# A change to a kernel

A Trainium2 kernel in Tile for eight cores. Each change is traced through the code before it is run; then its result is given, and at the end why.

## The inputs

From the reference program:

~~~python
D_MODEL = 2048
BATCH = 1
SEQ = 256
DEPTH = 2
N_A = DEPTH // 2
N_B = DEPTH - N_A
POOL_WINDOWS = (2, 4, 8, 16)
N_POOL_GROUPS = len(POOL_WINDOWS)
POOL_GROUP = D_MODEL // N_POOL_GROUPS
N_DIFF_HEADS = D_MODEL // 256
DIFF_HEAD_DIM = D_MODEL // N_DIFF_HEADS // 2
V_HEAD_DIM = 2 * DIFF_HEAD_DIM
ROT_DIM = DIFF_HEAD_DIM // 4
ROPE_THETA = 500000.0
Q_BLOCK = 128
D_FF = -(-8 * D_MODEL // (3 * 256)) * 256
EPS = 1e-6
kernel_name = "yoco_pool_diffattn_hybrid"
_drawn_inputs = setup_float32
def setup_float32(seed: int = 0) -> dict:
    key = jax.random.key(0)
    ks = jax.random.split(key, 20)
    f32 = jnp.float32
    D = D_MODEL
    def gain(k, shape):
        return 1.0 + 0.05 * jax.random.normal(k, shape, f32)
    return {
        "x": jax.random.normal(ks[0], (BATCH, SEQ, D), f32),
        "norm_mix_pre": gain(ks[1], (DEPTH, D)),
        "norm_mix_post": gain(ks[2], (DEPTH, D)),
        "norm_ffn_pre": gain(ks[3], (DEPTH, D)),
        "norm_ffn_post": gain(ks[4], (DEPTH, D)),
        "w_pool": jax.random.normal(ks[5], (N_A, N_POOL_GROUPS, POOL_GROUP, POOL_GROUP), f32) * POOL_GROUP ** -0.5,
        "pool_scale": 1.0 + 0.1 * jax.random.normal(ks[6], (N_A, D), f32),
        "kv_norm": gain(ks[7], (D,)),
        "w_kv": jax.random.normal(ks[8], (D, 2 * D), f32) * D ** -0.5,
        "w_q": jax.random.normal(ks[9], (N_B, D, D), f32) * D ** -0.5,
        "lambda_q1": 0.1 * jax.random.normal(ks[10], (N_B, DIFF_HEAD_DIM), f32),
        "lambda_k1": 0.1 * jax.random.normal(ks[11], (N_B, DIFF_HEAD_DIM), f32),
        "lambda_q2": 0.1 * jax.random.normal(ks[12], (N_B, DIFF_HEAD_DIM), f32),
        "lambda_k2": 0.1 * jax.random.normal(ks[13], (N_B, DIFF_HEAD_DIM), f32),
        "subln_gain": gain(ks[14], (N_B, V_HEAD_DIM)),
        "w_o": jax.random.normal(ks[15], (N_B, D, D), f32) * D ** -0.5,
        "w_ffn_gate": jax.random.normal(ks[16], (DEPTH, D, D_FF), f32) * D ** -0.5,
        "w_ffn_up": jax.random.normal(ks[17], (DEPTH, D, D_FF), f32) * D ** -0.5,
        "w_ffn_down": jax.random.normal(ks[18], (DEPTH, D_FF, D), f32) * D_FF ** -0.5,
    }
def setup_float32(seed=0):
    import zlib
    import numpy as np
    out = dict(_drawn_inputs(seed))
    spreads = {}
    factors = {}
    for name, (base, spread) in spreads.items():
        noise = np.random.default_rng([zlib.crc32(name.encode()), seed]).standard_normal(out[name].shape)
        drawn = base * np.exp(spread * noise) if base else spread * noise
        out[name] = __import__('jax').numpy.asarray(drawn.astype(out[name].dtype))
    for name, factor in factors.items():
        out[name] = (out[name] * factor).astype(out[name].dtype)
    return out
def setup_inputs():
    return {k: jnp.asarray(v).astype(jnp.bfloat16) for k, v in setup_float32(0).items()}
~~~

## The kernel

This version passes the check below. Parts that the changes do not touch are left out, as marked.

~~~python
import math
from contextlib import ExitStack
import ml_dtypes
import numpy as np
import concourse.bass as bass
from concourse import mybir
from concourse.replica_groups import CoreAddress, get_dma_mask_from_physical, logical_to_physical_core_id
BF = mybir.dt.bfloat16
F32 = mybir.dt.float32
I32 = mybir.dt.int32
AF = mybir.ActivationFunctionType
ALU = mybir.AluOpType
AX = mybir.AxisListType
D = 2048
S = 256
NC = 8
KC = 16
FF = 704
EPS = 1e-6
WINDOWS = (2, 4, 8, 16)
LAMBDA_INIT = 0.8 - 0.6 * math.exp(-0.3)
GROUPS = [list(range(8))]
def input_shard_spec():
    eight = ("core_a", "core_b", "hbm")
    return {
        "w_ffn_gate": (None, None, eight),
        "w_ffn_up": (None, None, eight),
        "w_ffn_down": (None, eight, None),
        "w_q": (None, None, eight),
        "w_o": (None, eight, None),
    }
# ... lines 32 to 65 left out
def _f32_consts():
    inv = 500000.0 ** (-np.arange(0, 32, 2, dtype=np.float64) / 32)
    ang = np.arange(S, dtype=np.float64)[None, :] * inv[:, None]
    cos = np.ones((128, S))
    sin = np.zeros((128, S))
    cos[0:16] = np.cos(ang)
    cos[16:32] = np.cos(ang)
    sin[0:16] = np.sin(ang)
    sin[16:32] = np.sin(ang)
    return np.concatenate([cos, sin], axis=1).astype(np.float32)
_ROUTES = {}
# ... lines 77 to 93 left out
class Order:
    def __init__(self):
        self.now = 0.0
        self.events = {}
        self.tasks = []
        self.free = {"g": [0, 1, 2, 3, 4, 5], "y": [0], "st": [0]}
    def add(self, prio, gen):
        self.tasks.append({"prio": prio, "at": 0.0, "event": None, "bank": None, "gen": gen, "give": None})
    def drive(self, gen):
        give = None
        while True:
            try:
                step = gen.send(give)
            except StopIteration:
                return
            give = self.free[step[1]].pop(0) if step[0] == "acq" else None
            if step[0] == "rel":
                self.free[step[1]].append(step[2])
            elif step[0] == "set":
                self.events[step[1]] = step[2]
            elif step[0] == "wait":
                return
    def ready(self, t):
        if t["event"] is not None:
            if t["event"] not in self.events:
                return False
            t["at"], t["event"] = max(t["at"], self.events[t["event"]]), None
        return t["bank"] is None or bool(self.free[t["bank"]])
    def run(self):
        while self.tasks:
            ready = [t for t in self.tasks if self.ready(t)]
            assert ready, [(t["event"], t["bank"]) for t in self.tasks]
            due = [t for t in ready if t["at"] <= self.now]
            if not due:
                self.now = min(t["at"] for t in ready)
                continue
            t = min(due, key=lambda t: t["prio"])
            if t["bank"] is not None:
                t["give"], t["bank"] = self.free[t["bank"]].pop(0), None
            give, t["give"] = t["give"], None
            try:
                step = t["gen"].send(give)
            except StopIteration:
                self.tasks.remove(t)
                continue
            if step[0] == "pe":
                self.now += step[1]
                t["at"] = self.now
            elif step[0] == "lat":
                t["at"] = self.now + step[1]
            elif step[0] == "set":
                self.events[step[1]] = self.now + step[2]
            elif step[0] == "acq":
                t["bank"] = step[1]
            elif step[0] == "rel":
                self.free[step[1]].append(step[2])
            else:
                t["event"] = step[1]
def kernel(tc, ins, outs):
# ... lines 153 to 157 left out
    with ExitStack() as st:
        const = st.enter_context(tc.sbuf_pool(name="const", bufs=1))
# ... lines 160 to 162 left out
        hb = [const.tile([128, 8, 256], BF, name=f"hb{h}") for h in range(2)]
        rin = [const.tile([128, 2048], BF, name=f"rin{h}") for h in range(2)]
# ... lines 165 to 174 left out
MM = 66
AG_PIECES = ((0, 4), (4, 8), (8, 16))
NSEM = 6 * len(AG_PIECES) + 6 * 4 + 2 + 14
SCALE = 128.0 ** -0.5
def v3(ap):
    return ap.rearrange("p (k t) -> p k t", t=16)
class Kernel:
    def __init__(self, tc, ins, outs, pid, const, wpool, work, psum, hb, rin, cc, sems, bfc_d, f32c_d, ptab_d):
        self.__dict__.update(locals())
        self.nc = tc.nc
        self.last_pe = None
        self.inc = 16
    def mm(self, out, lhsT, rhs, start, stop, **kw):
        self.last_pe = self.nc.tensor.matmul(out, lhsT=lhsT, rhs=rhs, start=start, stop=stop, **kw)
    def bank(self, cls):
        i = yield ("acq", cls)
        tag = f"{cls}{i}"
        return self.psum.tile([128, 512], F32, name=tag, tag=tag, bufs=1), ("rel", cls, i)
    def wt(self, shape, dt, name, tag=None, bufs=1):
        return self.work.tile(shape, dt, name=name, tag=tag or name, bufs=bufs)
    def rsqrt(self, out, ms, tmp, scale=1.0):
        p = ms.shape[0]
        self.nc.scalar.activation(tmp, ms, AF.Ln, bias=self.eps[0:p, :], scale=scale)
        self.nc.scalar.activation(out, tmp, AF.Exp, scale=-0.5)
    def load(self, out, in_, after=None):
        d = self.nc.sync.dma_start(out=out, in_=in_)
        if after is not None:
            self.tc.add_manual_dep(
                d.ins, after.ins.name,
                mybir.DependencyInfo(mybir.DependencyClass.Sync, mybir.DependencyReason.DATA), reason="paced load",
            )
        return d
# ... lines 207 to 219 left out
    def settle(self, keep):
        for entry in [e for e in self.sent[: len(self.sent) - keep] if e[1] == e[3]]:
            self.sent.remove(entry)
            local, n, srcs, _ = entry
            self.cc.wait_inc(local, n, acquire_for_writing=srcs, block_collective=True)
    def send_ag(self, h, hs, k0, k1, key):
        if k0 == 0:
            self.settle(1)
            self.sent.append([next(self.sems), 0, [hs[:]], 16 * len(AG_PIECES)])
            self.ag_entry = self.sent[-1]
        self.ag_entry[1] += 16
        sem = next(self.sems)
        a, b = 16 * k0, 16 * k1
        self.exchange(sem, self.ag_entry[0], lambda d: hs[:, a:b], lambda r: self.hb[h][:, r, a:b])
        self.pending[key] = (sem, self.hb[h][:, :, a:b])
    def send_a2a(self, h, src, c, key):
        if key[:-1] not in self.a2a:
            self.settle(1)
# ... lines 238 to 248 left out
    def arrive(self, key):
        sem, ap = self.pending.pop(key)
        self.cc.wait_inc(sem, 16, acquire=[ap])
    def setup(self):
        nc, const, wpool, ins, pid = self.nc, self.const, self.wpool, self.ins, self.pid
        self.pending, self.sent, self.a2a = {}, [], {}
        self.xo = const.tile([64, D], BF, name="xo")
        self.ptab = const.tile([64, 256], BF, name="ptab_s")
        nc.scalar.preload_act_table_set("natural_log_exp_and_others")
        sA = nc.s_assert_within(
            nc.sync.snap((pid > 0) * (pid * 16 - 16)), 0, 96,
            skip_runtime_bounds_check_because="pid is in 0..7, so the start is 0 or 16 * (pid - 1)",
        )
        self.load(self.xo[0:32, :], ins["x"][0, bass.ds(sA, 32), :])
        self.load(self.xo[32:64, :], ins["x"][0, bass.ds(pid * 16 + 112, 32), :])
        self.load(self.ptab[:], self.ptab_d[bass.ds(pid * 64, 64), :])
        g1t = const.tile([128, 128], BF, name="g1t")
        bfc = const.tile([128, 1552], BF, name="bfc_s")
        nc.scalar.dma_start(out=bfc[:, 0:144], in_=self.bfc_d[:, 0:144])
        for i, n in enumerate(["norm_mix_pre", "norm_mix_post", "norm_ffn_pre", "norm_ffn_post"]):
            nc.scalar.dma_start(out=g1t[32 * i : 32 * i + 32, :], in_=ins[n][:, :].rearrange("l (k p) -> (l k) p", p=128))
        g2t = const.tile([32, 128], BF, name="g2t")
        nc.gpsimd.dma_start(out=g2t[16:32, :], in_=ins["pool_scale"][0, :].rearrange("(k p) -> k p", p=128))
        nc.gpsimd.dma_start(out=g2t[0:16, :], in_=ins["kv_norm"][:].rearrange("(k p) -> k p", p=128))
        f32c = const.tile([128, 512], F32, name="f32c_s")
        gtok = const.tile([128, 256], BF, name="gtok")
# ... lines 275 to 279 left out
        for g in range(4):
            t = self.sm()
            self.load(t[:].rearrange("p (k n) -> p k n", k=4), ins["w_pool"][0, g, :, :].rearrange("(k p) n -> p k n", p=128))
            self.wp.append(t[:].rearrange("p (k n) -> p k n", k=4))
        self.gu = {0: [None] * 8, 1: [None] * 8}
        self.wd = {}
        self.wdz = const.tile([128, 2, 2048], BF, name="wdz")
        self.load_gu(0, 0)
        self.load_gu(0, 1)
        self.eps = const.tile([128, 1], F32, name="eps")
        self.ones = const.tile([128, 128], F32, name="ones")
        self.blk = const.tile([128, 128], F32, name="blk")
        self.acts = [const.tile([128, 6, 128], BF, name=f"act{h}") for h in range(2)]
        nc.vector.memset(self.eps[:], EPS)
        nc.vector.memset(self.ones[:], 1.0 / D)
        for a in self.acts:
            nc.gpsimd.memset(a[0:64, 0, :], 0.0)
        nc.gpsimd.memset(self.wdz[0:64, :, :], 0.0)
        ps = self.psum.tile([128, 512], F32, name="g5", tag="g5", bufs=1)
        self.mm(ps[:, 0:128], g1t[:], self.ident, True, True)
        self.mm(ps[:, 128:160], g2t[:], bfc[0:32, 0:32], True, True)
        self.G = const.tile([128, 160], F32, name="G")
        nc.vector.tensor_copy(self.G[:], ps[:, 0:160])
        self.xT = [const.tile([128, 256], F32, name=f"xT{h}") for h in range(2)]
        self.sxx = [const.tile([128, 16], F32, name=f"sxx{h}") for h in range(2)]
        self.xgp = [const.tile([128, 256], F32, name=f"xgp{h}") for h in range(2)]
    def setup_late(self):
        nc, const, ins = self.nc, self.const, self.ins
        nc.gpsimd.dma_start(out=self.bfc[:, 144:1552], in_=self.bfc_d[:, 144:1552])
        nc.gpsimd.dma_start(out=self.f32c[:], in_=self.f32c_d[:, :])
        for j in range(8):
            src = ins["norm_ffn_post"][1, 256 * j : 256 * j + 256].partition_broadcast(16)
            nc.gpsimd.dma_start(out=self.gtok[16 * j : 16 * j + 16, :], in_=src)
    def lambdas(self):
        nc, const, ins = self.nc, self.const, self.ins
        g3t = const.tile([6, 128], BF, name="g3t")
        nc.gpsimd.dma_start(out=g3t[0:2, :], in_=ins["subln_gain"][0, :].rearrange("(k p) -> k p", p=128))
        for i, n in enumerate(["lambda_q1", "lambda_k1", "lambda_q2", "lambda_k2"]):
            nc.gpsimd.dma_start(out=g3t[2 + i : 3 + i, :], in_=ins[n][:, :])
        yield ("lat", 0)
        ps, rel = yield from self.bank("g")
        self.mm(ps[:, 0:6], g3t[:], self.bfc[0:6, 0:6], True, True)
        G = const.tile([128, 6], F32, name="G3")
        nc.vector.tensor_copy(G[:], ps[:, 0:6])
        lp = const.tile([128, 2], F32, name="lp")
        lv = G[:, 2:6].rearrange("p (a b) -> p a b", b=2)
        nc.vector.tensor_tensor(lp[:].unsqueeze(2), lv[:, :, 0:1], lv[:, :, 1:2], ALU.mult)
        self.mm(ps[:, 8:10], self.ones[:], lp[:], True, True)
        le = const.tile([128, 2], F32, name="le")
        nc.scalar.activation(le[:], ps[:, 8:10], AF.Exp, scale=float(D))
        yield rel
        self.nlam = const.tile([128, 1], F32, name="nlam")
        nc.vector.tensor_tensor(self.nlam[:], le[:, 1:2], le[:, 0:1], ALU.subtract)
        nc.vector.tensor_scalar(self.nlam[:], self.nlam[:], -LAMBDA_INIT, None, ALU.add)
        self.subg = const.tile([128, 2], F32, name="subg")
        nc.vector.tensor_scalar(self.subg[:], G[:, 0:2], 1.0 - LAMBDA_INIT, None, ALU.mult)
        nc.vector.tensor_copy(self.blk[:], self.bfc[:, 400:528])
    def gain(self, vec, l=0):
        i = {"mix_pre": 0, "mix_post": 32, "ffn_pre": 64, "ffn_post": 96, "kv": 128, "pool": 144}[vec] + 16 * l
        return self.G[:, i : i + 16]
    def sm(self):
        return self.wpool.tile([128, 2048], BF, name="sm", tag="sm", bufs=8)
    def load_gu(self, l, kp, after=None):
        t = self.wpool.tile([128, 2, 1408], BF, name="gu", tag="gu", bufs=8)
        for i, n in enumerate(("w_ffn_gate", "w_ffn_up")):
            src = self.ins[n][l, 256 * kp : 256 * kp + 256, :].rearrange("(k p) n -> p k n", p=128)
            self.load(t[:, :, FF * i : FF * i + FF], src, after)
        self.gu[l][kp] = t
    def load_wd(self, l, c, after=None):
        t = self.wpool.tile([128, 5, 512], BF, name="wd", tag="wd", bufs=4)
        w = self.ins["w_ffn_down"][l, 64:704, 512 * c : 512 * c + 512]
        self.load(t[:], w.rearrange("(k p) n -> p k n", p=128), after)
        if c == 0:
            self.load(self.wdz[64:128, l, :], self.ins["w_ffn_down"][l, 0:64, :], after)
        self.wd[l, c] = t
    def loads(self):
        ins, pid = self.ins, self.pid
        q = ins["w_q"][0, :, :].rearrange("(k p) n -> p k n", p=128)
        k = ins["w_kv"][:, bass.ds(pid * 256, 256)].rearrange("(k p) n -> p k n", p=128)
        v = ins["w_kv"][:, bass.ds(pid * 256 + 2048, 256)].rearrange("(k p) n -> p k n", p=128)
        self.wqkv = {}
        for half in range(2):
            for n, src, g in (("q", q, self.gain("mix_pre", 1)), ("k", k, self.gain("kv")), ("v", v, self.gain("kv"))):
                t = self.sm()
                t3 = t[:].rearrange("p (k n) -> p k n", k=8)
                self.load(t3, src[:, 8 * half : 8 * half + 8, :], self.last_pe)
                self.wqkv[n, half] = (t3, g[:, 8 * half : 8 * half + 8])
                yield ("lat", 1800)
                yield ("set", "w%s%d" % (n, half), 2500)
        self.wo = []
        for i in range(2):
            t = self.sm()
            self.load(t[:], ins["w_o"][0, 128 * i : 128 * i + 128, :], self.last_pe)
            self.wo.append(t)
            yield ("lat", 2200)
        yield ("set", "wo", 2500)
        for kp in range(8):
            self.load_gu(1, kp, self.last_pe)
            yield ("set", "gu1_%d" % kp, 5000)
            yield ("lat", 3000)
        for c in range(4):
            self.load_wd(1, c, self.last_pe)
            yield ("set", "wd1_%d" % c, 5000)
            yield ("lat", 3000)
    def scale_weights(self):
        for half in range(2):
            for n in "qkv":
                yield ("wait", "w%s%d" % (n, half))
                t3, g = self.wqkv[n, half]
                for k in range(8):
                    self.nc.vector.tensor_scalar(t3[:, k, :], t3[:, k, :], g[:, k : k + 1], None, ALU.mult)
                    if k % 2:
                        yield ("lat", 300)
                yield ("set", "s%s%d" % (n, half), 100)
    def pool(self):
        nc, const, xo = self.nc, self.const, self.xo
        ssq = const.tile([64, 3], F32, name="ssq")
# ... lines 397 to 404 left out
        r0 = const.tile([64, 2], F32, name="r0")
# ... lines 406 to 408 left out
        mixT = const.tile([128, 16, 32], BF, name="mixT")
        sums = []
        for b in range(2):
            ps, rel = yield from self.bank("g")
            for kk in range(8):
                k = 8 * b + kk
                self.mm(ps[:, 64 * kk : 64 * kk + 64], xo[:, 128 * k : 128 * k + 128], pv[:, k // 4, :], True, True)
            pr = ps[:].rearrange("p (k c) -> p k c", k=8)
            nc.vector.tensor_tensor(
                mixT[:, 8 * b : 8 * b + 8, :], pr[:, :, 0:32],
                self.gain("mix_pre", 0)[:, 8 * b : 8 * b + 8].unsqueeze(2).to_broadcast([128, 8, 32]), ALU.mult,
            )
            for h in range(2):
                nc.scalar.copy(v3(self.xT[h][:])[:, 8 * b : 8 * b + 8, :], pr[:, :, 32 + 16 * h : 48 + 16 * h])
            yield rel
        for h in range(2):
            x3 = v3(self.xT[h][:])
            nc.vector.tensor_tensor(v3(self.xgp[h][:]), x3, self.gain("ffn_pre", 0).unsqueeze(2).to_broadcast([128, 16, 16]), ALU.mult)
            sq = self.wt([128, 16, 16], F32, "psq", bufs=2)
            nc.scalar.activation(sq[:], x3, AF.Square)
            rd = self.wt([128, 16], F32, "prd", bufs=2)
            nc.vector.tensor_reduce(rd[:], sq[:].rearrange("p k t -> p t k"), AX.X, ALU.add)
            sums.append(rd)
        self.yp = const.tile([128, 16, 32], F32, name="yp")
        ps, rel = yield from self.bank("g")
        for g in range(4):
            for f in range(4 * g, 4 * g + 4):
                for c4 in range(4):
                    self.mm(
                        ps[:, 32 * f : 32 * f + 32], self.wp[g][:, c4, 128 * (f % 4) : 128 * (f % 4) + 128],
                        mixT[:, 4 * g + c4, :], c4 == 0, c4 == 3,
                    )
            nc.vector.tensor_tensor(
                self.yp[:, 4 * g : 4 * g + 4, :], ps[:, 128 * g : 128 * g + 128].rearrange("p (k t) -> p k t", t=32),
                self.gain("pool")[:, 4 * g : 4 * g + 4].unsqueeze(2).to_broadcast([128, 4, 32]), ALU.mult,
            )
            if g == 0:
                p, prel = yield from self.bank("y")
                for h in range(2):
                    self.mm(p[:, 16 * h : 16 * h + 16], self.ones[:], sums[h][:], True, True)
                    nc.scalar.copy(self.sxx[h][:], p[:, 16 * h : 16 * h + 16])
                yield prel
            yield ("set", "yp%d" % g, 0)
            yield ("wait", "stop")
        yield rel
    def prep(self, h, g_pre):
        nc = self.nc
        x3 = v3(self.xT[h][:])
        sq = self.wt([128, 16, 16], F32, "psq", bufs=2)
        nc.scalar.activation(sq[:], x3, AF.Square)
        rd = self.wt([128, 16], F32, "prd", bufs=2)
        nc.vector.tensor_reduce(rd[:], sq[:].rearrange("p k t -> p t k"), AX.X, ALU.add)
        p, rel = yield from self.bank("y")
        self.mm(p[:, 0:16], self.ones[:], rd[:], True, True)
        nc.scalar.copy(self.sxx[h][:], p[:, 0:16])
        yield rel
        if g_pre is not None:
            nc.vector.tensor_tensor(v3(self.xgp[h][:]), x3, g_pre.unsqueeze(2).to_broadcast([128, 16, 16]), ALU.mult)
    def chain(self, h, key, g_post, g_pre, out_key, next_pre, pool=False):
        nc = self.nc
        x3 = v3(self.xT[h][:])
        S4 = self.wt([128, 3, 16, 16], F32, "S4%d" % h)
        yg = self.wt([128, 256], F32, "yg%d" % h)
        ygp = self.wt([128, 256], F32, "ygp%d" % h) if g_pre is not None else yg
        yg3, ygp3 = v3(yg[:]), v3(ygp[:])
        rd = self.wt([128, 4, 48], F32, "rd%d" % h)
        y = sb = None
        def stat(c, sb):
            self.mm(sb[:, 0:48], self.ones[:], rd[:, c, :], c == 0, c == 3)
        for c in range(4):
            ks = slice(4 * c, 4 * c + 4)
            if pool:
                yield ("wait", "yp%d" % c)
                yc = self.yp[:, ks, 16 * h : 16 * h + 16]
            else:
                yield ("wait", key + str(c))
                if y is None:
                    y, yrel = yield from self.bank("y")
                self.arrive(key + str(c))
                for k in range(4 * c, 4 * c + 4):
                    self.mm(y[:, 16 * k : 16 * k + 16], self.rin[h][:, 128 * k : 128 * k + 128], self.sel16, True, True)
                yc = v3(y[:, 0:256])[:, ks, :]
            if c:
                if sb is None:
                    sb, srel = yield from self.bank("g" if pool else "st")
                stat(c - 1, sb)
            yield ("pe", 140)
            def bc(g):
                return g[:, ks].unsqueeze(2).to_broadcast([128, 4, 16])
            nc.vector.tensor_tensor(yg3[:, ks, :], yc, bc(g_post), ALU.mult)
            nc.scalar.activation(S4[:, 0, ks, :], yc, AF.Square)
            nc.vector.tensor_tensor(S4[:, 2, ks, :], x3[:, ks, :], yg3[:, ks, :], ALU.mult)
            nc.scalar.activation(S4[:, 1, ks, :], yg3[:, ks, :], AF.Square)
            nc.vector.tensor_reduce(
                rd[:, c, :].rearrange("p (s t) -> p s t", s=3), S4[:, :, ks, :].rearrange("p s k t -> p s t k"), AX.X, ALU.add
            )
            if g_pre is not None:
                nc.vector.tensor_tensor(ygp3[:, ks, :], yg3[:, ks, :], bc(g_pre), ALU.mult)
        if y is not None:
            yield yrel
        yield ("lat", 1100)
        stat(3, sb)
        yield ("pe", 130)
        r1 = self.wt([128, 16], F32, "r1%d" % h)
        r2 = self.wt([128, 16], F32, "r2%d" % h)
        tmp = self.wt([128, 16], F32, "rtmp%d" % h)
        a = self.wt([128, 16], F32, "ra%d" % h)
        self.rsqrt(r1[:], sb[:, 0:16], tmp[:])
        nc.vector.tensor_tensor(a[:], sb[:, 16:32], r1[:], ALU.mult)
        nc.vector.scalar_tensor_tensor(a[:], sb[:, 32:48], 2.0, a[:], ALU.mult, ALU.add)
        nc.vector.tensor_tensor(a[:], a[:], r1[:], ALU.mult)
        nc.vector.tensor_tensor(a[:], a[:], self.sxx[h][:], ALU.add)
        self.rsqrt(r2[:], a[:], tmp[:])
        yield srel
        def bt(r, n=16):
            return r[:].unsqueeze(1).to_broadcast([128, n, 16])
        t = self.wt([128, 256], F32, "xn%d" % h)
        src = self.xgp[h] if g_pre is not None else self.xT[h]
        nc.vector.tensor_tensor(v3(t[:]), ygp3, bt(r1), ALU.mult)
        nc.vector.tensor_tensor(t[:], t[:], src[:], ALU.add)
        hs = self.wt([128, 256], BF, "hs", bufs=4)
        for i, (k0, k1) in enumerate(AG_PIECES):
            d = nc.vector.tensor_tensor(v3(hs[:])[:, k0:k1, :], v3(t[:])[:, k0:k1, :], bt(r2, k1 - k0), ALU.mult)
            self.last_hs = d
            self.send_ag(h, hs, k0, k1, out_key + str(i))
            yield ("set", out_key + str(i), (4600, 5800, 8200)[i])
        if pool:
            yield ("wait", "stop")
        yield ("lat", 1800)
        if g_pre is not None:
            nc.vector.tensor_tensor(yg3, yg3, bt(r1), ALU.mult)
            nc.vector.tensor_tensor(self.xT[h][:], self.xT[h][:], yg[:], ALU.add)
        else:
            nc.vector.tensor_copy(self.xT[h][:], t[:])
        yield ("set", "x_" + out_key, 400)
        if next_pre != "final":
            yield ("lat", 600)
            yield from self.prep(h, next_pre)
    BANKS = (
        (FF - 64, 0, 128, 256),
        (384, 512, FF + 64, FF + 192),
        (FF + 320, FF + 448, FF + 576),
    )
    def hview(self, h, k):
        return self.hb[h][:, :, 16 * k : 16 * k + 16]
    def gu_evac(self, h, bi, p, s):
        nc, a = self.nc, self.acts[h]
        p3 = p[:].rearrange("p (b t) -> p b t", t=128)
        lo, hi = slice(0, 64), slice(64, 128)
        if bi == 2:
            nc.vector.tensor_tensor(a[:, 3:6, :], s[:, 3:6, :], p3[:, 0:3, :], ALU.mult)
            return
        n = 4 if bi == 0 else 2
        e = self.wt([128, 4, 128], F32, "sig")
        e = e[:, 0:n, :]
        nc.scalar.activation(e, p3[:, 0:n, :], AF.Exp, scale=-1.0)
        nc.scalar.activation(e, e, AF.Ln, bias=1.0)
        nc.scalar.activation(e, e, AF.Exp, scale=-1.0)
        if bi == 0:
            nc.vector.tensor_tensor(s[lo, 1:4, :], p3[hi, 1:4, :], e[hi, 1:4, :], ALU.mult)
            nc.vector.tensor_tensor(s[hi, 0:3, :], p3[lo, 1:4, :], e[lo, 1:4, :], ALU.mult)
            nc.vector.tensor_tensor(s[hi, 5, :], p3[lo, 0, :], e[lo, 0, :], ALU.mult)
            nc.vector.tensor_tensor(a[hi, 0, :], s[hi, 0, :], p3[hi, 0, :], ALU.mult)
        else:
            nc.vector.tensor_tensor(s[lo, 4:6, :], p3[hi, 0:2, :], e[hi, 0:2, :], ALU.mult)
            nc.vector.tensor_tensor(s[hi, 3:5, :], p3[lo, 0:2, :], e[lo, 0:2, :], ALU.mult)
            nc.vector.tensor_tensor(a[:, 1:3, :], s[:, 1:3, :], p3[:, 2:4, :], ALU.mult)
    def gu_mm(self, l, h, p, bi, k, start, stop):
        t = self.gu[l][k // 2]
        for j, o in enumerate(self.BANKS[bi]):
            self.mm(
                p[:, 128 * j : 128 * j + 128], t[:, k % 2, o : o + 128], self.hview(h, k), start and j == 0, stop,
                skip_group_check=True,
            )
    def ffn(self, l, h, in_key, out_key, phases, bank_split=False):
        s = self.wt([128, 6, 128], F32, "silu%d" % h)
        banks, rels = [None] * 3, [None] * 3
        arrived = 0
        groups = [(0,), (1, 2)] if bank_split else [(0, 1, 2)]
        for grp in groups:
            for k0, k1 in phases:
                if grp[0] == 0:
                    for i, (a, b) in enumerate(AG_PIECES):
                        if i == arrived and a < k1:
                            yield ("wait", in_key + str(i))
                            self.arrive(in_key + str(i))
                            arrived += 1
                for kp in range(k0 // 2, k1 // 2):
                    yield ("wait", "gu%d_%d" % (l, kp))
                for bi in grp:
                    if banks[bi] is None:
                        banks[bi], rels[bi] = yield from self.bank("g")
                    n = len(self.BANKS[bi])
                    for j, o in enumerate(self.BANKS[bi]):
                        for k in range(k0, k1):
                            t = self.gu[l][k // 2]
                            self.mm(
                                banks[bi][:, 128 * j : 128 * j + 128], t[:, k % 2, o : o + 128], self.hview(h, k),
                                k == 0 and j == 0, k == 15, skip_group_check=True,
                            )
                        yield ("pe", (k1 - k0) * MM)
                    if k1 == 16:
                        self.gu_evac(h, bi, banks[bi], s)
                        yield rels[bi]
        yield ("lat", 900)
        for c in range(4):
            yield ("wait", "wd%d_%d" % (l, c))
            p, rel = yield from self.bank("g")
            for kc in range(6):
                w = self.wd[l, c][:, kc - 1, :] if kc else self.wdz[:, l, 512 * c : 512 * c + 512]
                self.mm(p[:], self.acts[h][:, kc, :], w, kc == 0, kc == 5)
                if kc % 2:
                    yield ("pe", 8 * MM)
            d = self.wt([128, 512], BF, "dnp", bufs=12)
            if c % 2:
                nc_op = self.nc.vector.tensor_copy(d[:], p[:])
            else:
                nc_op = self.nc.scalar.copy(d[:], p[:])
            yield rel
            self.send_a2a(h, d, c, out_key + str(c))
            yield ("set", out_key + str(c), 3800)
    def attention(self, h, in_key, out_key):
        nc = self.nc
        nk = h + 1
        yield ("wait", in_key + "0")
        p, prel = yield from self.bank("g")
        pvv, vrel = yield from self.bank("g")
        for i, (k0, k1) in enumerate(AG_PIECES):
            yield ("wait", in_key + str(i))
            self.arrive(in_key + str(i))
            for n, dst, o in (("q", p, 0), ("k", p, 256), ("v", pvv, 0)):
                if i in (0, 2):
                    yield ("wait", "s%s%d" % (n, k0 // 8))
                w = self.wqkv[n, k0 // 8][0]
                for j in range(2):
                    for k in range(k0, k1):
                        self.mm(
                            dst[:, o + 128 * j : o + 128 * j + 128], w[:, k % 8, 128 * j : 128 * j + 128], self.hview(h, k),
                            k == 0 and j == 0 and n != "k", k == 15, skip_group_check=True,
                        )
                    yield ("pe", (k1 - k0) * MM)
        qs = self.wt([128, 512], BF, "qs%d" % h)
        nc.scalar.copy(qs[:], p[:])
        vT = self.wt([128, 256], BF, "vT%d" % h)
        nc.vector.tensor_copy(vT[:], pvv[:, 0:256])
        yield ("lat", 800)
        pr, rrel = yield from self.bank("g")
        self.mm(pr[:], self.rot, qs[:], True, True)
        for j in range(2):
            self.mm(pvv[:, 256 + 128 * j : 384 + 128 * j], vT[:, 128 * j : 128 * j + 128], self.ident, True, True)
        yield ("pe", 8 * MM)
        t1 = self.wt([128, 4, 128], F32, "t1%d" % h)
        t2 = self.wt([128, 4, 128], F32, "t2%d" % h)
        cb = self.cosT[:, 128 * h : 128 * h + 128].unsqueeze(1).to_broadcast([128, 4, 128])
        sb = self.sinT[:, 128 * h : 128 * h + 128].unsqueeze(1).to_broadcast([128, 4, 128])
# ... lines 664 to 674 left out
        ps, rel = yield from self.bank("g")
# ... lines 676 to 700 left out
        pt, rel = yield from self.bank("g")
# ... lines 702 to 708 left out
        po, rel = yield from self.bank("g")
        for c in range(2):
            for b in range(nk):
# ... lines 712 to 714 left out
                )
        yield ("pe", 2 * nk * MM)
        oT = self.wt([128, 2, 128], BF, "oT%d" % h)
        for c in range(2):
# ... lines 719 to 721 left out
        yield rel
        yield ("lat", 600)
        pq, rel = yield from self.bank("g")
        for c in range(2):
            self.mm(pq[:, 0:1], osq[:, 128 * c : 128 * c + 128], self.ones[:, 0:1], c == 0, c == 1)
        yield ("pe", 300)
        ro = self.wt([128, 2], F32, "ro%d" % h)
        self.rsqrt(ro[:, 0:1], pq[:, 0:1], ro[:, 1:2], scale=float(D) / 256.0)
        yield rel
        yield ("wait", "wo")
        for c in range(4):
            pd, rel = yield from self.bank("g")
            for kc in range(2):
                self.mm(pd[:], oT[:, kc, :], self.wo[kc][:, 512 * c : 512 * c + 512], kc == 0, kc == 1)
            yield ("pe", 8 * MM)
            d = self.wt([128, 512], BF, "dnp", bufs=12)
            if c % 2:
                nc.vector.tensor_scalar(d[:], pd[:], ro[:, 0:1], None, ALU.mult)
            else:
                nc.scalar.activation(d[:], pd[:], AF.Copy, scale=ro[:, 0:1])
            yield rel
            self.send_a2a(h, d, c, out_key + str(c))
            yield ("set", out_key + str(c), 3800)
    def x_tok(self, h, key):
        nc = self.nc
        yield ("wait", "x_" + key)
        xz = self.wt([128, 2, 1152], BF, "xz")
        nc.gpsimd.memset(xz[:], 0.0)
        self.xtk[h] = self.const.tile([128, 256], F32, name=f"xtk{h}")
        x4 = self.xT[h][:].rearrange("p (j u t) -> p u j t", u=2, t=16)
        for u in range(2):
            nc.vector.tensor_copy(xz[:, u, :].rearrange("p (j c) -> p j c", c=144)[:, :, 0:16], x4[:, u, :, :])
        yield ("lat", 2500)
        p, rel = yield from self.bank("y")
        for u in range(2):
            for j in range(8):
                self.mm(
                    p[:, 128 * u : 128 * u + 128], xz[:, u, 128 * j : 128 * j + 128], self.ident, j == 0, j == 7,
                )
            yield ("pe", 8 * MM)
        nc.scalar.copy(self.xtk[h][:], p[:, 0:256])
        yield rel
    def final(self, h, key):
        nc = self.nc
        yield ("wait", key + "0")
        p, rel = yield from self.bank("y")
        shift = self.bfc[:, 528:1552].rearrange("p (j m) -> p j m", j=8)
        for c in range(4):
            yield ("wait", key + str(c))
            self.arrive(key + str(c))
            for j in (2 * c, 2 * c + 1):
                self.mm(p[:, 0:256], shift[:, j, :], self.rin[h][:, 256 * j : 256 * j + 256], j == 0, j == 7)
            yield ("pe", 4 * MM)
        sq = self.wt([128, 256], F32, "fsq", tag="t2%d" % h)
        fs = self.wt([128, 1], F32, "fs")
        nc.scalar.activation(sq[:], p[:, 0:256], AF.Square, accum_out=fs[:])
        pg = self.wt([128, 256], F32, "pg", tag="t1%d" % h)
        nc.vector.tensor_tensor(pg[:], p[:, 0:256], self.gtok[:], ALU.mult)
        yield ("lat", 700)
        yield rel
        pm, rel = yield from self.bank("st")
        self.mm(pm[:, 0:1], self.blk[:], fs[:], True, True)
        yield ("pe", 200)
        r = self.wt([128, 2], F32, "fr")
        self.rsqrt(r[:, 0:1], pm[:, 0:1], r[:, 1:2])
        yield rel
        ob = self.wt([128, 256], BF, "ob", bufs=2)
        nc.vector.scalar_tensor_tensor(ob[:], pg[:], r[:, 0:1], self.xtk[h][:], ALU.mult, ALU.add)
        sem = next(self.sems)
        local = next(self.sems)
        self.exchange(sem, local, lambda d: ob[:], lambda r: self.hb[h][:, r, :], only0=True)
        self.sent.append([local, 16, [ob[:]], 16])
        self.cc.wait_inc(sem, 16, acquire=[self.hb[h][:]])
        for j in range(8):
            dst = self.outs[0][0, 128 * h : 128 * h + 128, 256 * j : 256 * j + 256].rearrange("(R t) c -> t R c", t=16)
            eng = nc.sync if j % 2 else nc.scalar
            eng.dma_start(out=dst, in_=self.hb[h][16 * j : 16 * j + 16, :, :])
    def build(self):
        self.xtk = {}
        self.kT = self.const.tile([128, 2, 256], BF, name="kT")
        self.vt = [self.const.tile([128, 256], BF, name=f"vt{h}") for h in range(2)]
        self.setup()
        g = self.gain
        order = Order()
        ffn0 = g("ffn_post", 0)
        pool = self.pool()
        chains = [
            self.chain(h, None, g("mix_post", 0), g("ffn_pre", 0), n, None, pool=True) for h, n in ((0, "agA0_"), (1, "agB0_"))
        ]
        for c in chains:
            order.drive(c)
        for gi in range(4):
            order.drive(pool)
            for h in range(2):
                order.drive(chains[h])
                if gi == 3:
                    self.load_gu(0, 2 + h, self.last_hs)
        order.drive(pool)
        for c in chains:
            order.drive(c)
        for i in range(3):
            order.events["agB0_%d" % i] += 2500
        for kp in range(4, 8):
            self.load_gu(0, kp, self.last_hs)
        for kp in range(8):
            order.events["gu0_%d" % kp] = max(0, kp - 1) * 2300
        order.events["agA0_0"] = 0
        for c in range(4):
            self.load_wd(0, c)
            order.events["wd0_%d" % c] = 16000 + 2300 * c
        self.setup_late()
        order.add(2, self.lambdas())
        def loads():
            yield ("lat", 24000)
            gen = self.loads()
            yield from gen
        order.add(9, loads())
        order.add(8, self.scale_weights())
        order.add(4, self.ffn(0, 0, "agA0_", "raA0_", [(2 * i, 2 * i + 2) for i in range(8)]))
        order.add(5, self.ffn(0, 1, "agB0_", "raB0_", AG_PIECES, bank_split=True))
        order.add(0, self.chain(0, "raA0_", ffn0, None, "agA1_", g("ffn_pre", 1)))
        order.add(1, self.chain(1, "raB0_", ffn0, None, "agB1_", g("ffn_pre", 1)))
        order.add(2, self.attention(0, "agA1_", "raA1_"))
        order.add(3, self.attention(1, "agB1_", "raB1_"))
        order.add(0, self.chain(0, "raA1_", g("mix_post", 1), g("ffn_pre", 1), "agA2_", "final"))
        order.add(1, self.chain(1, "raB1_", g("mix_post", 1), g("ffn_pre", 1), "agB2_", "final"))
        order.add(6, self.ffn(1, 0, "agA2_", "raA2_", AG_PIECES))
        order.add(7, self.ffn(1, 1, "agB2_", "raB2_", AG_PIECES))
        order.add(6, self.x_tok(0, "agA2_"))
        order.add(7, self.x_tok(1, "agB2_"))
        order.add(0, self.final(0, "raA2_"))
        order.add(1, self.final(1, "raB2_"))
        order.run()
        self.settle(0)
~~~

## The check

Each version is built for the chip and then run in the instruction-level simulator with its race detector on. The run must end, and the outputs must be finite and agree with the reference within bounds. A version can fail by a data race, a semaphore race, a deadlock, NaN or inf, wrong values, a read of memory that it has not written, or a refusal by the build. The simulator fills memory that was never written with NaN and refuses most reads of bytes that still belong to an earlier tile. Tile gives a tile its slot at its first write; tiles of one tag take their slots in the order in which the code first writes them, while other ready work may be reordered; a deadlock over slots is found when the kernel is built. The race detector takes semaphore waits and drains, with what follows from them, as order. Queue order serves between TensorE's matmuls and transposes, except in the row-tile case below; on another engine it does not order a compute instruction's write after an earlier compute instruction's read, whatever the distance. It also counts as data races, when nothing orders them, two engines on one PSUM bank and 32-partition quadrant, reads included; two matmuls from different row tiles of one tiling mode into one bank and quadrant; and two Pool instructions in which different Q7 cores both read or both write the same 16 partitions, the cores being counted from each operand's start partition. A wait on an engine's compute instruction covers its earlier compute instructions. Most reads of SBUF or PSUM bytes last written under another tensor's name are refused, padding included.

## Change 1, to the kernel above

~~~diff
--- before.py
+++ after.py
@@ -292,6 +292,8 @@
         self.acts = [const.tile([128, 6, 128], BF, name=f"act{h}") for h in range(2)]
         nc.vector.memset(self.eps[:], EPS)
         nc.vector.memset(self.ones[:], 1.0 / D)
+        self.onesb = const.tile([128, 128], BF, name="onesb")
+        nc.vector.memset(self.onesb[:], 1.0 / D)
         for a in self.acts:
             nc.gpsimd.memset(a[0:64, 0, :], 0.0)
         nc.gpsimd.memset(self.wdz[0:64, :, :], 0.0)
@@ -316,7 +318,7 @@
         nc.gpsimd.dma_start(out=g3t[0:2, :], in_=ins["subln_gain"][0, :].rearrange("(k p) -> k p", p=128))
         for i, n in enumerate(["lambda_q1", "lambda_k1", "lambda_q2", "lambda_k2"]):
             nc.gpsimd.dma_start(out=g3t[2 + i : 3 + i, :], in_=ins[n][:, :])
-        yield ("lat", 0)
+        yield ("lat", 30000)
         ps, rel = yield from self.bank("g")
         self.mm(ps[:, 0:6], g3t[:], self.bfc[0:6, 0:6], True, True)
         G = const.tile([128, 6], F32, name="G3")
@@ -442,15 +444,13 @@
                 self.yp[:, 4 * g : 4 * g + 4, :], ps[:, 128 * g : 128 * g + 128].rearrange("p (k t) -> p k t", t=32),
                 self.gain("pool")[:, 4 * g : 4 * g + 4].unsqueeze(2).to_broadcast([128, 4, 32]), ALU.mult,
             )
-            if g == 0:
-                p, prel = yield from self.bank("y")
-                for h in range(2):
-                    self.mm(p[:, 16 * h : 16 * h + 16], self.ones[:], sums[h][:], True, True)
-                    nc.scalar.copy(self.sxx[h][:], p[:, 16 * h : 16 * h + 16])
-                yield prel
-            yield ("set", "yp%d" % g, 0)
-            yield ("wait", "stop")
-        yield rel
+        p, prel = yield from self.bank("y")
+        for h in range(2):
+            self.mm(p[:, 16 * h : 16 * h + 16], self.ones[:], sums[h][:], True, True)
+            nc.scalar.copy(self.sxx[h][:], p[:, 16 * h : 16 * h + 16])
+        yield prel
+        yield rel
+        yield ("set", "yp", 0)
     def prep(self, h, g_pre):
         nc = self.nc
         x3 = v3(self.xT[h][:])
@@ -467,47 +467,46 @@
     def chain(self, h, key, g_post, g_pre, out_key, next_pre, pool=False):
         nc = self.nc
         x3 = v3(self.xT[h][:])
-        S4 = self.wt([128, 3, 16, 16], F32, "S4%d" % h)
+        S4 = self.wt([128, 3, 16, 16], BF, "S4%d" % h)
         yg = self.wt([128, 256], F32, "yg%d" % h)
         ygp = self.wt([128, 256], F32, "ygp%d" % h) if g_pre is not None else yg
         yg3, ygp3 = v3(yg[:]), v3(ygp[:])
-        rd = self.wt([128, 4, 48], F32, "rd%d" % h)
         y = sb = None
-        def stat(c, sb):
-            self.mm(sb[:, 0:48], self.ones[:], rd[:, c, :], c == 0, c == 3)
-        for c in range(4):
-            ks = slice(4 * c, 4 * c + 4)
+        pieces = ((0, 8), (8, 16)) if pool else tuple((4 * c, 4 * c + 4) for c in range(4))
+        def stat(k0, k1):
+            for k in range(k0, k1):
+                self.mm(sb[:, 0:48], self.onesb[:], S4[:, :, k, :], k == 0, k == 15)
+        for c, (k0, k1) in enumerate(pieces):
+            ks = slice(k0, k1)
             if pool:
-                yield ("wait", "yp%d" % c)
+                if c == 0:
+                    yield ("wait", "yp")
                 yc = self.yp[:, ks, 16 * h : 16 * h + 16]
             else:
                 yield ("wait", key + str(c))
                 if y is None:
                     y, yrel = yield from self.bank("y")
                 self.arrive(key + str(c))
-                for k in range(4 * c, 4 * c + 4):
+                for k in range(k0, k1):
                     self.mm(y[:, 16 * k : 16 * k + 16], self.rin[h][:, 128 * k : 128 * k + 128], self.sel16, True, True)
                 yc = v3(y[:, 0:256])[:, ks, :]
             if c:
                 if sb is None:
                     sb, srel = yield from self.bank("g" if pool else "st")
-                stat(c - 1, sb)
-            yield ("pe", 140)
+                stat(*pieces[c - 1])
+            yield ("pe", 260)
             def bc(g):
-                return g[:, ks].unsqueeze(2).to_broadcast([128, 4, 16])
+                return g[:, ks].unsqueeze(2).to_broadcast([128, k1 - k0, 16])
             nc.vector.tensor_tensor(yg3[:, ks, :], yc, bc(g_post), ALU.mult)
             nc.scalar.activation(S4[:, 0, ks, :], yc, AF.Square)
             nc.vector.tensor_tensor(S4[:, 2, ks, :], x3[:, ks, :], yg3[:, ks, :], ALU.mult)
             nc.scalar.activation(S4[:, 1, ks, :], yg3[:, ks, :], AF.Square)
-            nc.vector.tensor_reduce(
-                rd[:, c, :].rearrange("p (s t) -> p s t", s=3), S4[:, :, ks, :].rearrange("p s k t -> p s t k"), AX.X, ALU.add
-            )
             if g_pre is not None:
                 nc.vector.tensor_tensor(ygp3[:, ks, :], yg3[:, ks, :], bc(g_pre), ALU.mult)
         if y is not None:
             yield yrel
-        yield ("lat", 1100)
-        stat(3, sb)
+        yield ("lat", 700)
+        stat(*pieces[-1])
         yield ("pe", 130)
         r1 = self.wt([128, 16], F32, "r1%d" % h)
         r2 = self.wt([128, 16], F32, "r2%d" % h)
@@ -524,10 +523,13 @@
             return r[:].unsqueeze(1).to_broadcast([128, n, 16])
         t = self.wt([128, 256], F32, "xn%d" % h)
         src = self.xgp[h] if g_pre is not None else self.xT[h]
-        nc.vector.tensor_tensor(v3(t[:]), ygp3, bt(r1), ALU.mult)
-        nc.vector.tensor_tensor(t[:], t[:], src[:], ALU.add)
         hs = self.wt([128, 256], BF, "hs", bufs=4)
         for i, (k0, k1) in enumerate(AG_PIECES):
+            if i < 2:
+                kk = slice(k0, k1) if i == 0 else slice(k0, 16)
+                n = kk.stop - kk.start
+                nc.vector.tensor_tensor(v3(t[:])[:, kk, :], ygp3[:, kk, :], bt(r1, n), ALU.mult)
+                nc.vector.tensor_tensor(v3(t[:])[:, kk, :], v3(t[:])[:, kk, :], v3(src[:])[:, kk, :], ALU.add)
             d = nc.vector.tensor_tensor(v3(hs[:])[:, k0:k1, :], v3(t[:])[:, k0:k1, :], bt(r2, k1 - k0), ALU.mult)
             self.last_hs = d
             self.send_ag(h, hs, k0, k1, out_key + str(i))
@@ -551,16 +553,12 @@
     )
     def hview(self, h, k):
         return self.hb[h][:, :, 16 * k : 16 * k + 16]
-    def gu_evac(self, h, bi, p, s):
+    def gate_evac(self, h, bi, p, s):
         nc, a = self.nc, self.acts[h]
         p3 = p[:].rearrange("p (b t) -> p b t", t=128)
         lo, hi = slice(0, 64), slice(64, 128)
-        if bi == 2:
-            nc.vector.tensor_tensor(a[:, 3:6, :], s[:, 3:6, :], p3[:, 0:3, :], ALU.mult)
-            return
         n = 4 if bi == 0 else 2
-        e = self.wt([128, 4, 128], F32, "sig")
-        e = e[:, 0:n, :]
+        e = self.wt([128, 4, 128], F32, "sig", bufs=2)[:, 0:n, :]
         nc.scalar.activation(e, p3[:, 0:n, :], AF.Exp, scale=-1.0)
         nc.scalar.activation(e, e, AF.Ln, bias=1.0)
         nc.scalar.activation(e, e, AF.Exp, scale=-1.0)
@@ -572,14 +570,12 @@
         else:
             nc.vector.tensor_tensor(s[lo, 4:6, :], p3[hi, 0:2, :], e[hi, 0:2, :], ALU.mult)
             nc.vector.tensor_tensor(s[hi, 3:5, :], p3[lo, 0:2, :], e[lo, 0:2, :], ALU.mult)
-            nc.vector.tensor_tensor(a[:, 1:3, :], s[:, 1:3, :], p3[:, 2:4, :], ALU.mult)
-    def gu_mm(self, l, h, p, bi, k, start, stop):
-        t = self.gu[l][k // 2]
-        for j, o in enumerate(self.BANKS[bi]):
-            self.mm(
-                p[:, 128 * j : 128 * j + 128], t[:, k % 2, o : o + 128], self.hview(h, k), start and j == 0, stop,
-                skip_group_check=True,
-            )
+    def up_evac(self, h, bi, p, s):
+        a, p3 = self.acts[h], p[:].rearrange("p (b t) -> p b t", t=128)
+        if bi == 1:
+            self.nc.vector.tensor_tensor(a[:, 1:3, :], s[:, 1:3, :], p3[:, 2:4, :], ALU.mult)
+        elif bi == 2:
+            self.nc.vector.tensor_tensor(a[:, 3:6, :], s[:, 3:6, :], p3[:, 0:3, :], ALU.mult)
     def ffn(self, l, h, in_key, out_key, phases, bank_split=False):
         s = self.wt([128, 6, 128], F32, "silu%d" % h)
         banks, rels = [None] * 3, [None] * 3
@@ -607,8 +603,10 @@
                                 k == 0 and j == 0, k == 15, skip_group_check=True,
                             )
                         yield ("pe", (k1 - k0) * MM)
+                        if k1 == 16 and (bi, j) in ((0, 3), (1, 1)):
+                            self.gate_evac(h, bi, banks[bi], s)
                     if k1 == 16:
-                        self.gu_evac(h, bi, banks[bi], s)
+                        self.up_evac(h, bi, banks[bi], s)
                         yield rels[bi]
         yield ("lat", 900)
         for c in range(4):
@@ -794,7 +792,7 @@
         self.cc.wait_inc(sem, 16, acquire=[self.hb[h][:]])
         for j in range(8):
             dst = self.outs[0][0, 128 * h : 128 * h + 128, 256 * j : 256 * j + 256].rearrange("(R t) c -> t R c", t=16)
-            eng = nc.sync if j % 2 else nc.scalar
+            eng = nc.sync if j % 2 or not h else nc.scalar
             eng.dma_start(out=dst, in_=self.hb[h][16 * j : 16 * j + 16, :, :])
     def build(self):
         self.xtk = {}
@@ -808,17 +806,12 @@
         chains = [
             self.chain(h, None, g("mix_post", 0), g("ffn_pre", 0), n, None, pool=True) for h, n in ((0, "agA0_"), (1, "agB0_"))
         ]
-        for c in chains:
-            order.drive(c)
-        for gi in range(4):
-            order.drive(pool)
+        order.drive(pool)
+        for step in range(3):
             for h in range(2):
                 order.drive(chains[h])
-                if gi == 3:
+                if step == 1:
                     self.load_gu(0, 2 + h, self.last_hs)
-        order.drive(pool)
-        for c in chains:
-            order.drive(c)
         for i in range(3):
             order.events["agB0_%d" % i] += 2500
         for kp in range(4, 8):
@@ -835,9 +828,9 @@
             yield ("lat", 24000)
             gen = self.loads()
             yield from gen
-        order.add(9, loads())
-        order.add(8, self.scale_weights())
-        order.add(4, self.ffn(0, 0, "agA0_", "raA0_", [(2 * i, 2 * i + 2) for i in range(8)]))
+        order.add(-2, loads())
+        order.add(-1, self.scale_weights())
+        order.add(4, self.ffn(0, 0, "agA0_", "raA0_", [(2 * i, 2 * i + 2) for i in range(6)] + [(12, 16)]))
         order.add(5, self.ffn(0, 1, "agB0_", "raB0_", AG_PIECES, bank_split=True))
         order.add(0, self.chain(0, "raA0_", ffn0, None, "agA1_", g("ffn_pre", 1)))
         order.add(1, self.chain(1, "raB0_", ffn0, None, "agB1_", g("ffn_pre", 1)))
~~~

### Trace

1. Hunks in order.
- setup: new const tile `onesb` [128,128] BF, set by a VectorE memset.
- lambdas: `("lat", 0)` becomes `("lat", 30000)`; this affects when the g-bank matmuls and `nlam`, `subg`, `blk` are emitted.
- pool: the `sxx` block (bank y0) moves after the four groups; the "stop" waits go; one event "yp" replaces yp0..yp3.
- chain: `S4` becomes BF; `rd` and its `tensor_reduce` go; `stat` runs 16 bf16 matmuls into `sb[:, 0:48]`; pool pieces are (0,8),(8,16); `t` is built in two parts.
- gate_evac/up_evac: `gu_evac` is split; "sig" has bufs=2; `gu_mm` is removed.
- ffn: the gate evacuation is called inside the j loop.
- final: all h=0 outputs go on sync.
- build: new driving order; loads at priority -2, scale at -1; the last two phases merge into (12,16).

2. `onesb` and space. `nc.vector.memset(self.onesb[:], 1.0 / D)` writes all 128x128 before any chain is driven, and 1/2048 is a power of two, so exact in bf16. Per partition: +256 (onesb), +2048 (second sig slot), -2x1536 (S4), -2x768 (rd), which is -2304 bytes net. Space shrinks.

3. The driving by hand. `drive` returns only at a "wait" or at the end. Formerly five pool drives met four "stop" waits and the end, so the omitted lines of pool hold no further wait that would stop it. Now one drive runs to the end: g0 and g1 for the transposes, g2 for yp, y0 for the sums, both released, then `("set", "yp", 0)`. Free g is [3,4,5,0,1,2].
Chains have two waits, "yp" and "stop". Step 0 stops at "yp". Step 1 runs chain 0 through both pieces (sb = g3), the sends and up to "stop"; `last_hs` is set before `load_gu(0, 2 + h, self.last_hs)`. Step 2 finishes. The events agB0_0..2 exist before the `+= 2500`. Counts agree.

4. `sxx`: is it read before it is written? `a[:] + self.sxx[h][:]` is emitted in step 1, after the pool generator ended and so after both ScalarE copies. The second sums matmul into bank y0 follows a ScalarE read of that bank. Tile orders pairs of engines within one PSUM tensor by bank.

5. `stat` by hand. Pool: `stat(0,8)` gives k=0 start, k=1..7 add; `stat(8,16)` gives k=8..14 add, k=15 stop. Other chains: (0,4),(4,8),(8,12),(12,16) give the same sixteen, one start. `sb` is bound before the first call (c=1), and the closure reads it at the call. The bank is a whole tile held from c=1 until `yield srel`, so no other `first_mm` clears its bits, the hazard the Trainium skill's PSUM page describes.
The operands are `onesb` BF and `S4[:, :, k, :]` BF [128,3,16] with steps 256 and 1; 48 output columns. A three-dimensional moving operand against a flat output is also what `hview` feeds. Both are in SBUF, K=128: legal.

6. Does each matmul read written S4 bytes? Piece c writes rows 0, 1 and 2 over `ks` before `stat(*pieces[c])` is emitted, and every k of 0..15 falls in a piece. Dropping `tensor_reduce` removes a DVE read, and the matmul reads take its place in Tile's tracking for the one-slot S4 tags.
Accuracy: each square or product is rounded to bf16 and 2048 of them are summed in fp32 PSUM, so rounding averages far below the bf16 of `hs`. No reduction now writes a narrow type.

7. Cross-core overwrite: `hs` depends on `r2`, which needs all sixteen stat matmuls, which need every `y` matmul on `rin`. An all-gather send therefore still follows the last read of `rin`, as it did through `rd`. The body of exchange is left out and unchanged. The semaphore draws per send are unchanged.

8. `t` in parts: i=0 writes 0:4, i=1 writes 4:16 (n=12), i=2 none; hs pieces read 0:4, 4:8, 8:16. The later `tensor_copy(self.xT[h][:], t[:])` finds all 16 written.

9. The gate split, layer 0, h=0. The last phase is (12,16). Bank 0 has j=0..3; after j=3 all four blocks hold k up to 15, and `gate_evac(h, 0)` reads them. Bank 1 holds o=384, 512 (gate) and 768, 896 (up); after j=1 the gate columns are complete.
`gate_evac(h, 1)` then reads `p3[:, 0:2]` while matmuls j=2 and j=3 into the same bank are still to come. Is that a bank collision? Both accesses are of one PSUM tile, and Tile serialises two engines on one bank within a tensor, so j=2 waits for the ScalarE Exp and the two DVE reads. Those matmuls carry `k == 0 and j == 0` false, so bits set in earlier phases stay and they add. The PSUM page allows a synchronised read in mid-group.
Can that wait loop? The DVE reads need e from ScalarE and the s slot, none of which needs j=2. No cycle.

10. s coverage: lo 1:4 and 4:6; hi 0:3, 5 and 3:5. `up_evac` reads s[:,1:3] and s[:,3:6]; all written. Block 0 of `a`, hi half, is still made in gate_evac's bank-0 branch; the lo half is the memset zero. sig slots rotate over one call site with one bufs value.

11. Phases: k1=2 takes piece 0; (4,6) takes piece 1 since 4<6; (8,10) takes piece 2; (12,16) waits gu0_6 and gu0_7. k=0 starts once, k=15 stops.

12. lambdas at 30000: is `self.nlam` needed sooner? ffn(0,0) cannot finish its gates before 13800 + 11·4·66 = 16704. Its last down block waits for 22900, so raA0_3 is no earlier than 22900+1584+3800 = 28284. The chain adds 260+700+130+4600, so agA1_0 is at least 33974. Attention(0) then still has its projections. Above lambdas stand only chains and loads, which take little or no PE time. ffn(0,1) holds at most two g banks, so a bank is free at 30000. Once the bank is granted, nothing waits before `yield rel`. The attributes exist in time.

13. loads at -2: 24000 plus six times 1800 gives 34800, wo ends at 39200, and gu1_0 is emitted there. It reuses a gu slot whose last reader is ffn(0,1). PE work for both gate parts and the first down is about 23232+6336 = 29568 ns plus gaps, with its end near 31000, so those matmuls are already emitted. `sm` tiles 9 to 12 reuse the pool weights, whose matmuls were emitted in build. `last_pe` is always an earlier matmul. scale_weights still waits for "w..." before the DVE writes, and attention for "s...".

14. Bank stalls in Order: could g banks be held in a circle? Layer-1 ffn for h starts only after attention h and its chain, so three ffn banks meet at most one attention; lambdas releases at once. Attention's hidden bank releases are unchanged and not judged here. No circle shows in the printed lines.

15. Outputs: eight h=0 stores on sync follow every load in emission, and each depends on a receipt whose senders precede their own stores. No cross-core circle.

16. Weighing: no certain fault. The riskiest new access is the evacuation of bank 1's gates between matmuls of that bank; `p` being one PSUM tile, serialised by bank, closes it. Second is the moved emission order, closed by the timings of steps 12 and 13. The forecast is a pass.

Verdict before the run: it passes the check (chance of passing: 85 in 100).

### Result

The version read memory that it had not written, or went out of bounds.

~~~text
concourse.bass_interp.WorkerFailure: Worker process crashed during simulation: 1 (exit code 1), 2 (exit code 1), 7 (exit code 1)
Worker 1 raised RuntimeError: Attempt to read data for sbuf tensor xtk0_15375 (id: 171) accessed memory that's uninitialized
(The other workers' errors are in this exception's `raised`, and on stderr.)
~~~

## Trying a fix

The message names `xtk0`, the tile of `x_tok(0)`, read before any write. Its only printed writer is `nc.scalar.copy(self.xtk[h][:], p[:, 0:256])`, its only printed reader the last `scalar_tensor_tensor` of `final(0)`. No event joins them; both need the one y bank. `x_tok` creates the tile, then waits at priority 6 behind `ffn(1, 0)`, equal and earlier in the list. `final(0)`, priority 0, may take y0 after `raA2_0` and keep beating it up to the read, so the read is emitted without its producer. The line that set this off is likely `order.add(-2, loads())`, with the other timing edits: weight waits that gave `x_tok` its turns shrink. A repair must order emission itself. An event awaited before `final` takes y does so without a bank circle, and covers `xtk1` too.

~~~diff
--- before.py
+++ after.py
@@ -760,6 +760,8 @@
         nc.scalar.copy(self.xtk[h][:], p[:, 0:256])
         yield rel
+        yield ("set", "xtk%d" % h, 0)
     def final(self, h, key):
         nc = self.nc
+        yield ("wait", "xtk%d" % h)
         yield ("wait", key + "0")
         p, rel = yield from self.bank("y")
~~~

Each `final` now starts only after its `x_tok` has emitted the copy, so Tile sees the write before the read for both halves. `final` holds no bank while it waits, and `x_tok` needs nothing from `final`, so no circle forms. Tiles, space and semaphore draws stay the same in number. The remaining risk is the shifted order of y0 users and of the final sends, or a fault that the crash hid; both look small. Chance of passing: 84 in 100.

The patched version passed the check.

The run confirms that a wait on an event set after the copy removes the failure; the patched version was not run on a chip. It cures the fault for both halves. Which edit took `x_tok`'s turns remains a guess, partly at left-out lines of `attention`. "`x_tok` needs nothing from `final`" is false: `x_tok(1)` may need the y bank that `final(0)` holds, though `final(0)` then releases it. Given up: `final`'s shift matmuls cannot start before `x_tok` is done. `final` reads `blk` with no event from `lambdas`.

## Why change 1 failed

The code decides: Tile builds dependencies from emission order, so a read emitted before its write gets no wait. Before the change only timing protected these lines. Likely `x_tok(0)` missed the `("lat", 900)` pause and starved through the downs: `raA2_0` falls due 1584 + 3800 = 5384 after they start, and they last at least 4 x 1584 = 6336. A chip would be harmed: `ob` would add whatever those bytes held.

The trace in hindsight. No step visited `x_tok` against `final`. Steps 4 and 12 asked the right question, whether a name is filled before its reader is emitted, but only for `sxx` and for what `lambdas` makes. Step 14 said "No circle shows in the printed lines" after counting g banks alone; `"y": [0]`, shared by `pool`, `prep`, chains, `x_tok` and `final`, was not counted. Step 13 checked the moved loads for slot reuse and never asked which lower-priority tasks lost their turns. Step 16's claim that the moved emission order was "closed by the timings of steps 12 and 13" was therefore false. Step 12's "Above `lambdas` stand only chains and loads" is false too: `scale_weights` at -1 and the two `final` tasks at 0 and 1 also stand above it, though the step's timings do not turn on them.

The printed code showed it: `final` waited only for `key` events, and `x_tok` set none. The sums in steps 2, 12 and 13 recount correctly; step 13's end near 31000 was an estimate.

To carry over. When a change shifts priorities or latencies in a build-time scheduler that fixes emission order, check, for every tile written by one task and read by another, that something other than timing emits the write first, such as an event, a chain of events or driving by hand, and count single-bank classes shared by both.
